# A change to a kernel

A Trainium2 kernel in Tile. Each change is traced through the code before it is run; then its result is given, and at the end why.

## The inputs

From the reference program:

~~~python
D_MODEL = 2048
BATCH = 1
SEQ = 256
DEPTH = 1
D_MIX = D_MODEL
MLSTM_WIDTH = D_MIX // 2
MLSTM_HEADS = 4
MLSTM_HEAD_DIM = MLSTM_WIDTH // MLSTM_HEADS
MLSTM_CHUNK = 128
CONV_WIDTH = 4
S5_WIDTH = D_MIX - MLSTM_WIDTH
S5_GROUP = 16
S5_GROUPS = S5_WIDTH // S5_GROUP
S5_STATE = 64
S5_DT_MIN = 1e-3
S5_DT_MAX = 1e-1
PEER_HEADS = 8
PEER_NKEYS = 128
PEER_EXPERTS = PEER_NKEYS * PEER_NKEYS
PEER_TOPK = 16
PEER_QDIM = 256
PEER_BLOCK = 128
RMS_EPS = 1e-6
N_IN = 4 * MLSTM_WIDTH + 2 * MLSTM_HEADS + S5_WIDTH
HEAD_DIM = 128
SB_HEADS = 6
SB_BLOCK = 128
DIL_GROUPS = ((128, 1), (512, 4), (2048, 16))
DIL_HEADS_PER_GROUP = 2
DIL_HEADS = DIL_HEADS_PER_GROUP * len(DIL_GROUPS)
GLA_HEADS = 4
GLA_DK = 128
GLA_DV = 256
GLA_GATE_RANK = 16
GLA_GATE_TAU = 16.0
GLA_CHUNK = 64
N_BRANCH = 3
D_FF = -(-8 * D_MODEL // (3 * 256)) * 256
N_MOD = 6
EPS = 1e-6
SB_W = SB_HEADS * HEAD_DIM
DIL_W = DIL_HEADS * HEAD_DIM
DIL_OUT_W = DIL_HEADS_PER_GROUP * HEAD_DIM
def setup_inputs(seed=0):
    out = dict(first_inputs(seed))
    for name, value in second_inputs(seed + 1).items():
        if name != "x":
            out[name + "_2"] = value
    return out
def setup_inputs(seed=0):
    import zlib
    import numpy as np
    out = dict(_drawn_inputs(seed))
    spreads = {}
    factors = {'s5_lambda_re': 47.088,
     'norm1_gain_2': 8.0,
     'norm2_gain_2': 8.0,
     'sb_q_gain_2': 34.215,
     'sb_k_gain_2': 30.419,
     'dil_q_gain_2': 8.0,
     'dil_k_gain_2': 8.0,
     'b_gla_a_2': 8.0,
     'gla_out_gain_2': 8.0}
    for name, (base, spread) in spreads.items():
        noise = np.random.default_rng([zlib.crc32(name.encode()), seed]).standard_normal(out[name].shape)
        drawn = base * np.exp(spread * noise) if base else spread * noise
        out[name] = __import__('jax').numpy.asarray(drawn.astype(out[name].dtype))
    for name, factor in factors.items():
        out[name] = (out[name] * factor).astype(out[name].dtype)
    return out
~~~

## The kernel

This version passes the check below. Parts that the changes do not touch are left out, as marked.

~~~python
import math
from contextlib import ExitStack, contextmanager
import numpy as np
import concourse.bass as bass
import concourse.bacc as bacc
import concourse.tile as tile
from concourse import mybir
from concourse.bass_utils import run_bass_kernel_spmd
F32 = mybir.dt.float32
F32R = mybir.dt.float32r
BF16 = mybir.dt.bfloat16
I32 = mybir.dt.int32
U32 = mybir.dt.uint32
U8 = mybir.dt.uint8
AF = mybir.ActivationFunctionType
OP = mybir.AluOpType
AX = mybir.AxisListType
PSUM = bass.MemoryType.PSUM
DRAM = bass.MemoryType.DRAM
D = 2048
T = 256
KD = D // 128
EPS = 1e-6
NEG = -1e30
RC = 1024
MW = 1024
S5G, S5P, S5H = 64, 64, 16
# ... lines 28 to 33 stand in the diff
    for n in widths:
        out.append(w[:, o:o + n].reshape(k // 128, 128, n).transpose(1, 0, 2).ravel())
        o += n
    assert o == w.shape[1]
    return np.concatenate(out)
def cols(v):
    v = np.asarray(v)
    return np.ascontiguousarray(v.reshape(-1, 128).T)
def rows(v):
    v = np.asarray(v).reshape(1, -1)
    return np.ascontiguousarray(np.broadcast_to(v, (128, v.shape[1])))
def layout(inp):
    a = {k: np.asarray(v) for k, v in inp.items()}
    o = {}
    o["x"] = a["x"][0]
    g1, w = a["norm1_g"][0], a["w_in"][0]
    q, k, v, og, gt, u = np.split(w, [MW, 2 * MW, 3 * MW, 4 * MW, 4 * MW + 8], axis=1)
    w2 = np.concatenate([u, gt, q[:, :512], k[:, :512], v[:, :512], og[:, :512],
                         q[:, 512:], k[:, 512:], v[:, 512:], og[:, 512:]], axis=1)
    o["w_in"] = pack(w2, W_IN_TILES)
# ... lines 54 to 75 left out
    o["peer_u"] = pack(a["peer_u"][0].reshape(128, 128, D).transpose(2, 1, 0).reshape(D, -1), [512] * 32)
# ... lines 77 to 84 left out
    gates = gates.reshape(D, 3, 4, 512)
# ... lines 86 to 88 left out
    wf = a["w_ffn_in_2"][0].reshape(D, 2, 22, 256).transpose(0, 2, 1, 3).reshape(D, -1)
# ... lines 90 to 92 left out
    o["vecs2"] = np.concatenate([cols(a["norm1_gain_2"][0]), cols(a["norm2_gain_2"][0]), cols(a["b_ada_2"][0])] + hg,
# ... lines 94 to 97 left out
class Kern:
    def __init__(self, tc, A, ctx):
        self.tc, self.nc, self.A, self.ctx = tc, tc.nc, A, ctx
        self.side = [[], []]
    def pool(self, name, bufs=1, space=None):
        return self.ctx.enter_context(self.tc.tile_pool(name=name, bufs=bufs, space=space) if space is not None
                                      else self.tc.tile_pool(name=name, bufs=bufs))
    def dump(self, name, ap):
        if name in self.A:
            self.nc.sync.dma_start(self.A[name], ap)
    def add_side(self, gen, q=0):
        self.side[q].append(gen)
    def step(self, n=1):
        for q in self.side:
            for _ in range(n):
# ... lines 113 to 118 left out
    def drain(self):
        while any(self.side):
            self.step()
    def setup(self):
# ... lines 123 to 144 left out
        nc.sync.dma_start(self.vecs, self.A["vecs"])
# ... lines 146 to 148 left out
    def stream(self, raws, sc, splits):
        old = getattr(self, "st", None), getattr(self, "stp", None)
        with self.tc.tile_pool(name="stream", bufs=1) as st:
# ... lines 152 to 154 left out
    def raw(self, src, n):
        r = self.st.tile([128, RC], F32, name="raw", bufs=self.stp[0])
        self.nc.sync.dma_start(r[:, :n], src)
        return r
    def split(self, r, n):
        nc = self.nc
        _, sc, bufs = self.stp
# ... lines 162 to 166 left out
    def gemm(self, wname, widths, KT, xh, xl, cb, steps=1, base=0):
        nc, w = self.nc, self.A[wname]
        off = base
        sc = self.stp[1]
        for i, wn in enumerate(widths):
            P = [self.psG.tile([128, 512], F32, name="g") for _ in range(2)]
            per = RC // wn
            sub = max(1, sc // wn)
            for k0 in range(0, KT, per):
# ... lines 176 to 178 left out
                for j0 in range(0, kn, sub):
                    jn = min(sub, kn - j0)
                    h, l = self.split(r[:, j0 * wn:(j0 + jn) * wn], jn * wn)
                    for j in range(jn):
                        k = k0 + j0 + j
                        hs, ls = h[:, j * wn:(j + 1) * wn], l[:, j * wn:(j + 1) * wn]
                        for tb in range(2):
                            t = slice(tb * 128, tb * 128 + 128)
                            o = P[tb][:, :wn]
                            nc.tensor.matmul(o, xl[:, k, t], hs, start=k == 0, stop=False)
                            nc.tensor.matmul(o, xh[:, k, t], hs, start=False, stop=False)
                            nc.tensor.matmul(o, xh[:, k, t], ls, start=False, stop=k == KT - 1)
# ... lines 191 to 195 left out
        V = self.nc.vector
# ... lines 197 to 203 left out
        V.tensor_tensor(t, r, r, op=OP.mult)
        V.tensor_tensor(t, t, v, op=OP.mult)
        V.tensor_scalar(t, t, -0.5, 1.5, op0=OP.mult, op1=OP.add)
        V.tensor_tensor(r, r, t, op=OP.mult)
        return r
    def transpose4(self, src_aps):
        p = self.bank()
        for i, s in enumerate(src_aps):
            self.nc.tensor.transpose(p[:, i * 128:(i + 1) * 128], s, self.ident)
        return p
    def norm_T(self, X, xh, xl, work, gain, shift=None):
        nc = self.nc
        for tb in range(2):
            sq = work.tile([128, D], F32, name="nsq", bufs=1)
            ss = work.tile([128, 1], F32, name="nss", bufs=2)
            nc.scalar.activation(sq, X[tb], AF.Square, accum_out=ss)
            r = self.rstd(work, ss, D)
            nc.vector.tensor_scalar(sq, X[tb], r, None, op0=OP.mult)
            t = slice(tb * 128, tb * 128 + 128)
            for q in range(4):
                p = self.transpose4([sq[:, (4 * q + i) * 128:(4 * q + i + 1) * 128] for i in range(4)])
                for i in range(4):
                    k = 4 * q + i
                    pi = p[:, i * 128:(i + 1) * 128]
                    g = gain[:, k:k + 1]
                    if shift is None:
                        nc.scalar.activation(xh[:, k, t], pi, AF.Copy, scale=g)
                        nc.vector.scalar_tensor_tensor(xl[:, k, t], pi, g, xh[:, k, t].bitcast(F32),
                                                       op0=OP.mult, op1=OP.subtract)
                    else:
                        s = shift[:, k:k + 1]
                        v = work.tile([128, 128], F32, name="nv", bufs=2)
                        nc.vector.tensor_scalar(v, pi, g, s, op0=OP.mult, op1=OP.add)
                        nc.scalar.activation(xh[:, k, t], v, AF.Copy)
                        nc.vector.tensor_tensor(xl[:, k, t], v, xh[:, k, t].bitcast(F32), op=OP.subtract)
    def s5_params(self, p):
        nc = self.nc
        prm = p.tile([128, 96 + 2048], F32, name="s5prm")
        nc.sync.dma_start(prm, self.A["s5p"])
        lre, lim, ldt = (prm[:, i * 32:(i + 1) * 32] for i in range(3))
        br, bi, cr, ci = (prm[:, 96 + i * 512:96 + (i + 1) * 512].rearrange("p (m h) -> p m h", m=32) for i in range(4))
# ... lines 245 to 248 left out
        V = nc.vector
        dt, mag, th = sm(), sm(), sm()
        nc.scalar.activation(dt, ldt, AF.Exp)
        V.tensor_tensor(mag, lre, dt, op=OP.mult)
        V.tensor_tensor(th, lim, dt, op=OP.mult)
# ... lines 254 to 257 left out
        V.tensor_scalar(k, k, MAGIC, None, op0=OP.subtract)
# ... lines 259 to 274 left out
        V.tensor_tensor(ar, mag, cs, op=OP.mult)
        V.tensor_tensor(ai, mag, sn, op=OP.mult)
        den, t1, t2, fr, fi, am = sm(), sm(), sm(), sm(), sm(), sm()
        V.tensor_tensor(den, lre, lre, op=OP.mult)
        V.tensor_tensor(t1, lim, lim, op=OP.mult)
        V.tensor_tensor(den, den, t1, op=OP.add)
        V.reciprocal(den, den)
        V.tensor_scalar(am, ar, 1.0, None, op0=OP.subtract)
        yield
        V.tensor_tensor(t1, am, lre, op=OP.mult)
        V.tensor_tensor(t2, ai, lim, op=OP.mult)
        V.tensor_tensor(t1, t1, t2, op=OP.add)
        V.tensor_tensor(fr, t1, den, op=OP.mult)
        V.tensor_tensor(t1, ai, lre, op=OP.mult)
        V.tensor_tensor(t2, am, lim, op=OP.mult)
        V.tensor_tensor(t1, t1, t2, op=OP.subtract)
        V.tensor_tensor(fi, t1, den, op=OP.mult)
# ... lines 292 to 310 left out
        V.tensor_copy(cpad[:, 0, :, :16], cr)
        V.tensor_scalar(cpad[:, 1, :, :16], ci, -1.0, None, op0=OP.mult)
        yield
        self.s5 = dict(pw=pw, fr=fr, fi=fi, br=br, bi=bi, cr=cr, ci=ci, cpad=cpad)
# ... lines 315 to 320 left out
    def s5_half(self, p, s, uT=None):
        nc, V, q5 = self.nc, self.nc.vector, self.s5
        pw = q5["pw"]
        ms = slice(16 * s, 16 * s + 16)
# ... lines 325 to 327 left out
        def cmul(dst_r, dst_i, xr, xi, yr, yi):
            bc = lambda z: z[:, :, None].to_broadcast([128, 16, 16])
# ... lines 330 to 345 left out
        for hf in range(2):
            pr = slice(hf * 64, hf * 64 + 64)
            b = self.bank()
            for n4 in range(4):
                for gr in range(4):
                    m = (4 * s + n4) * 4 + gr
                    o = b[gr * 32:gr * 32 + 32, n4 * 128:(n4 + 1) * 128]
                    for r in range(2):
                        nc.tensor.matmul(o, cpad[pr, r, m, :], GB[pr, r, m - 16 * s].rearrange("p j h -> p (j h)"),
                                         start=r == 0, stop=r == 1, skip_group_check=True,
                                         tile_position=(hf * 64, gr * 32))
# ... lines 357 to 361 left out
            q = hf * 2 + s
            dr = p.tile([128, 16, 16], F32, name="s5dr", bufs=1)
            nc.gpsimd.dma_start(dr.rearrange("p g o -> p (g o)"), self.A["s5d"][:, q * 256:(q + 1) * 256])
            V.tensor_tensor(dr, dr, self.dm[:, None, :].to_broadcast([128, 16, 16]), op=OP.mult)
# ... lines 366 to 380 left out
        for q in (2 * s, 2 * s + 1):
            b = self.bank()
            bv = b.rearrange("p (mq r hf x) -> p mq r hf x", mq=2, r=2, hf=2)
            for mq2 in range(2):
# ... lines 385 to 391 left out
                for hf in range(2):
                    for gr in range(4):
                        g = hf * 32 + mq * 4 + gr
                        nc.tensor.matmul(bv[gr * 32:gr * 32 + 32, mq2, :, hf, :], U[:, g, :],
                                         gt[:, gr, :, hf * 64:hf * 64 + 64], start=True, stop=True,
# ... lines 397 to 407 left out
    def s5_main(self, p, ys):
        nc, V = self.nc, self.nc.vector
        U, Vt = self.U, self.Vt
        pw, cr, ci = self.s5["pw"], self.s5["cr"], self.s5["ci"]
        E = nc.gpsimd
        G2s = {}
        def make_g2(s):
            ms = slice(16 * s, 16 * s + 16)
# ... lines 416 to 418 left out
            bc = lambda z: z[:, ms, None].to_broadcast([128, 16, 16])
            for i in range(8):
                xr, xi = pw[:, i, 0], pw[:, i, 1]
                E.tensor_tensor(tA, bc(xr), cr[:, ms], op=OP.mult)
# ... lines 423 to 425 left out
                E.tensor_tensor(tB, bc(xi), cr[:, ms], op=OP.mult)
# ... lines 427 to 441 left out
        for s in range(2):
# ... lines 443 to 445 left out
            for hf in range(2):
                q = hf * 2 + s
# ... lines 448 to 453 left out
                for n4 in range(4):
                    mq = s * 4 + n4
                    for gr in range(4):
                        g = hf * 32 + mq * 4 + gr
# ... lines 458 to 460 left out
                pr = slice(hf * 64, hf * 64 + 64)
                for n4 in range(4):
                    for gr in range(4):
                        m = (s * 4 + n4) * 4 + gr
                        o = b[gr * 32:gr * 32 + 32, n4 * 128:(n4 + 1) * 128]
                        for r in range(2):
                            nc.tensor.matmul(o, S[pr, :, r, m], G2[pr, r, m - 16 * s].rearrange("p i o -> p (i o)"),
                                             start=False, stop=r == 1, skip_group_check=True,
                                             tile_position=(hf * 64, gr * 32))
                h4 = hf * 8 + s * 4
# ... lines 471 to 485 left out
        nc.gpsimd.dma_start(glu.rearrange("p a b c -> p (a b c)"), self.A["glu"])
# ... lines 487 to 496 left out
    def mlstm_gates(self, p, gt):
        nc, V = self.nc, self.nc.vector
# ... lines 499 to 504 left out
        V.tensor_scalar(lf, x, 0.0, None, op0=OP.min)
        V.tensor_tensor(lf, lf, e, op=OP.subtract)
# ... lines 507 to 516 left out
        for c in range(2):
            pt = self.transpose4([r[:, c, h:h + 1].to_broadcast([128, 128]) for h in range(4)])
            rr = p.tile([128, 512], F32, name=f"mg_row{c}")
            nc.scalar.activation(rr, pt, AF.Copy)
            self.rrow.append(rr)
# ... lines 522 to 524 left out
        V.tensor_scalar(mu, mu, 0.0, None, op0=OP.max)
# ... lines 526 to 532 left out
        V.tensor_scalar(cm, self.jp, 0.0, NEG, op0=OP.is_gt, op1=OP.mult)
        self.cm = cm
        yield
    def mlstm_head(self, p, h, qT, kT, V1, hm):
        nc, V = self.nc, self.nc.vector
# ... lines 538 to 549 left out
        for c in range(2):
            t = slice(c * 128, c * 128 + 128)
# ... lines 552 to 597 left out
    def phase_a(self):
        nc, V, A = self.nc, self.nc.vector, self.A
        with ExitStack() as ex:
            xh = self.act.tile([128, KD, T], F32R, name="xh")
            xl = self.act.tile([128, KD, T], F32R, name="xl")
            with self.tc.tile_pool(name="pa0", bufs=1) as p0:
                X = []
                for tb in range(2):
                    x = p0.tile([128, D], F32, name=f"X{tb}")
                    nc.sync.dma_start(x, A["x"][tb * 128:(tb + 1) * 128, :])
                    X.append(x)
                self.norm_T(X, xh, xl, p0, self.vecs[:, 0:16])
            s5 = ex.enter_context(self.tc.tile_pool(name="s5", bufs=1))
# ... lines 611 to 615 left out
            nc.sync.dma_start(bg, A["b_gates"])
            self.add_side(self.s5_params(s5))
# ... lines 618 to 628 left out
            off = self.gemm("w_in", W_IN_TILES[:3], KD, xh, xl, cb_u, steps=1)
            self.dump("d_uT", uT.rearrange("p g j c -> p (g j c)"))
            self.add_side(self.s5_half(s5, 0, uT))
            self.add_side(self.s5_half(s5, 1))
            self.add_side(self.s5_main(s5, ys))
            self.add_side(self.mlstm_gates(mp, gt), 1)
# ... lines 635 to 638 left out
            def cb(i, P):
                half, kind = divmod(i, 4)
                if kind == 3:
# ... lines 642 to 644 left out
                    return self.add_side(fin(half, og), 1)
                if kind == 2:
# ... lines 647 to 650 left out
                    for h in range(2):
                        self.add_side(self.mlstm_head(mp, half * 2 + h, cur[0], cur[1], V1, hm), 1)
# ... lines 653 to 673 left out
            self.gemm("w_in", W_IN_TILES[3:], KD, xh, xl, cb, steps=2, base=off)
            self.drain()
            self.dump("d_ys", ys.rearrange("p a b -> p (a b)"))
            self.dump("d_hm", hm[1])
            mix_h = self.act.tile([128, KD, T], F32R, name="xh")
            mix_l = self.act.tile([128, KD, T], F32R, name="xl")
            nc.scalar.activation(mix_h[:, 8:16], ys, AF.Copy)
            V.tensor_tensor(mix_l[:, 8:16], ys, mix_h[:, 8:16].bitcast(F32), op=OP.subtract)
            for q in range(2):
                for tb in range(2):
                    z = hm[tb][:, q * 512:(q + 1) * 512]
                    b = self.transpose4([z[:, n * 128:(n + 1) * 128] for n in range(4)])
                    t = slice(tb * 128, tb * 128 + 128)
                    for n in range(4):
                        k = q * 4 + n
                        g = self.vecs[:, 48 + k:49 + k]
                        bn = b[:, n * 128:(n + 1) * 128]
                        nc.scalar.activation(mix_h[:, k, t], bn, AF.Copy, scale=g)
                        V.scalar_tensor_tensor(mix_l[:, k, t], bn, g, mix_h[:, k, t].bitcast(F32),
                                               op0=OP.mult, op1=OP.subtract)
        return mix_h, mix_l
    def mixer_out(self, X, mix_h, mix_l):
        nc, V, A = self.nc, self.nc.vector, self.A
        for tb in range(2):
            nc.sync.dma_start(X[tb], A["x"][tb * 128:(tb + 1) * 128, :])
        def cb_out(i, P):
            for tb in range(2):
                xs = X[tb][:, i * 512:(i + 1) * 512]
                V.tensor_tensor(xs, xs, P[tb], op=OP.add)
# ... lines 703 to 720 stand in the diff
        nc.sync.dma_start(sk.rearrange("p a b -> p (a b)"), A["subk"])
        v16, i16 = self.v16, self.i16
        def topk(sc, tb, hp):
            v, ix = v16[:, tb, hp], i16[:, tb, hp]
            V.max(v[:, 0:8], sc)
            V.max_index(ix[:, 0:8], v[:, 0:8], sc)
            s2 = p.tile([128, 128], F32, name="sc2", bufs=2)
            V.match_replace(s2, v[:, 0:8], sc, -3.0e38)
            V.max(v[:, 8:16], s2)
            V.max_index(ix[:, 8:16], v[:, 8:16], s2)
        def tops(i, tb, sc):
            for n in range(4):
                topk(sc[:, n * 128:(n + 1) * 128], tb, i * 4 + n)
                yield
        def cb(i, P):
            for tb in range(2):
                s = p.tile([128, 512], F32, name="pev", bufs=2)
                nc.scalar.activation(s, P[tb], AF.Copy)
                b = self.transpose4([s[:, n * 128:(n + 1) * 128] for n in range(4)])
                qt = p.tile([128, 512], F32, name="pqt", bufs=2)
# ... lines 741 to 747 left out
                self.add_side(tops(i, tb, sc))
        self.gemm("wq", [512] * 4, KD, xh, xl, cb)
    def peer_choose(self, ws):
        nc, V = self.nc, self.nc.vector
# ... lines 752 to 762 left out
        for tb in range(2):
# ... lines 764 to 770 left out
            for i0, ni, nj in self.CAND:
                for dst, src in ((cs, vv), (ce, fi)):
                    V.tensor_tensor(dst[:, :, o:o + ni * nj].rearrange("p h (i j) -> p h i j", i=ni),
                                    src[:, 0, :, i0:i0 + ni, None].to_broadcast([128, 8, ni, nj]),
                                    src[:, 1, :, None, 0:nj].to_broadcast([128, 8, ni, nj]), op=OP.add)
# ... lines 776 to 790 left out
            for h in range(8):
                oh = w(16, 50)
                V.tensor_tensor(oh, self.iota[:, None, 0:50].to_broadcast([128, 16, 50]),
                                pf[:, h, :, None].to_broadcast([128, 16, 50]), op=OP.is_equal)
                V.tensor_tensor(oh, oh, ce[:, h, None, :].to_broadcast([128, 16, 50]), op=OP.mult)
# ... lines 796 to 807 left out
            V.tensor_tensor(tv, tv, mx[:, :, None].to_broadcast([128, 8, 16]), op=OP.subtract)
# ... lines 809 to 811 left out
            V.tensor_tensor(tv, tv, mx[:, :, None].to_broadcast([128, 8, 16]), op=OP.mult)
            yield
            b = self.transpose4([ef[:, 0], ef[:, 1], tv.rearrange("p h k -> p (h k)")])
            t = slice(tb * 128, tb * 128 + 128)
# ... lines 816 to 819 left out
    def peer_u(self, p, AT, xh, xl):
        nc, V = self.nc, self.nc.vector
# ... lines 822 to 836 left out
        self.gemm("peer_u", [512] * 32, KD, xh, xl, cb)
        self.drain()
    def peer_gates(self, AT):
        nc, V, E = self.nc, self.nc.vector, self.nc.gpsimd
        O1 = self.v16.rearrange("p a b c -> p (a b c)").rearrange("p (n t i) -> p n t i", n=2, t=2)
        O2 = self.i16.rearrange("p a b c -> p (a b c)").bitcast(F32).rearrange("p (n t i) -> p n t i", n=2, t=2)
        io = self.iota[:, None, :].to_broadcast([128, 2, 128])
        for t0 in range(0, T, 4):
            b = self.bank()
            for n in range(2):
                t = slice(t0 + 2 * n, t0 + 2 * n + 2)
                bc = lambda z: z[:, t, None].to_broadcast([128, 2, 128])
# ... lines 849 to 868 left out
    def peer_v(self, p, AT, steps=1):
        nc, V = self.nc, self.nc.vector
        P = [[(self.psG if n < 2 else self.psS).tile([128, 512], F32, name="g" if n < 2 else "b") for n in range(4)]
             for tb in range(2)]
        v = self.A["peer_v"]
        sc = self.stp[1]
        for i2 in range(128):
# ... lines 876 to 879 left out
            for hf in range(D // RC):
                r = self.raw(bass.AP(tensor=v.tensor, offset=v.offset + i2 * D + hf * RC,
                                     ap=[[128 * D, 128], [1, RC]]), RC)
                for s0 in range(0, RC, sc):
                    h, l = self.split(r[:, s0:s0 + sc], sc)
                    for n2 in range(sc // 512):
                        hs, ls = h[:, n2 * 512:(n2 + 1) * 512], l[:, n2 * 512:(n2 + 1) * 512]
                        n = (hf * RC + s0) // 512 + n2
                        for tb in range(2):
                            o = P[tb][n]
                            t = slice(tb * 128, tb * 128 + 128)
                            nc.tensor.matmul(o, w[:, 1, t], hs, start=i2 == 0, stop=False)
                            nc.tensor.matmul(o, w[:, 0, t], hs, start=False, stop=False)
                            nc.tensor.matmul(o, w[:, 0, t], ls, start=False, stop=i2 == 127)
                self.step(steps)
        self.drain()
        return P
    def phase_b(self, pa_out):
        nc, V, A = self.nc, self.nc.vector, self.A
        tp = self.tc.tile_pool
        with tp(name="pb", bufs=1) as p:
            self.i1T, self.i2T, self.wT = (p.tile([128, T], F32, name=f"p{n}T") for n in range(3))
            self.v16 = p.tile([128, 2, 16, 16], F32, name="v16")
            self.i16 = p.tile([128, 2, 16, 16], U32, name="i16")
# ... lines 904 to 916 stand in the diff
                self.peer_scores(px, xh, xl)
                self.drain()
            with tp(name="pu", bufs=1) as pu, self.stream(4, 512, 3):
                AT = pu.tile([128, 2, T, 64], F32, name="AT")
                self.add_side(self.peer_choose(AT[:, 1].rearrange("p a b -> p (a b)")))
                self.add_side(self.peer_gates(AT))
                self.peer_u(pu, AT, xh, xl)
# ... lines 924 to 930 stand in the diff
                    nc.gpsimd.dma_start(h1[:, tb], self.h1d[tb * 128:(tb + 1) * 128])
                for tb in range(2):
                    for n in range(4):
                        z = h1[:, tb, n * 512:(n + 1) * 512]
                        V.tensor_tensor(z, z, P[tb][n], op=OP.add)
        def final_norm(p):
            X = []
            fg = self.act.tile([128, 2, D], F32, name="xl")
            nc.gpsimd.dma_start(fg[:, 0], A["fg_row"])
            for tb in range(2):
                x = p.tile([128, D], F32, name=f"X{tb}")
                ss = p.tile([128, 1], F32, name="fss", bufs=2)
                nc.scalar.activation(fg[:, 1], h1[:, tb], AF.Square, accum_out=ss)
                r = self.rstd(p, ss, D, "frs")
                V.scalar_tensor_tensor(x, h1[:, tb], r, fg[:, 0], op0=OP.mult, op1=OP.mult)
                X.append(x)
# ... lines 947 to 971 stand in the diff
    def masks(self, p):
        nc, V = self.nc, self.nc.vector
        jp = self.jp
        self.sbm = p.tile([128, 384], F32, name="sbm")
        V.memset(self.sbm, 1.0)
        for c in (0, 2):
            V.tensor_scalar(self.sbm[:, c * 128:(c + 1) * 128], jp, 0.0, None, op0=OP.is_gt)
        self.tris = p.tile([128, 128], F32, name="tris")
        V.tensor_scalar(self.tris, jp, 0.0, None, op0=OP.is_lt)
        di = p.tile([128, 384], I32, name="T5")
        V.tensor_scalar(di[:, 0:128], jp, -1.0, None, op0=OP.mult)
        V.tensor_scalar(di[:, 128:256], jp, -1.0, 128.0, op0=OP.mult, op1=OP.add)
        V.tensor_scalar(di[:, 256:384], jp, -1.0, None, op0=OP.mult)
        df = p.tile([128, 384], F32, name="hsq")
        V.tensor_copy(df, di)
        yield
        self.dbias = []
        for g, dil in enumerate((1, 4, 16)):
            m = p.tile([128, 384], F32, name="w0", bufs=2)
            V.tensor_scalar(m, df, 0.0, NEG, op0=OP.is_lt, op1=OP.mult)
# ... lines 992 to 1003 left out
            for hh in range(2):
# ... lines 1005 to 1007 left out
                self.dbias.append(b)
# ... lines 1009 to 1013 left out
        V.tensor_tensor(ii, ii, jj, op=OP.bitwise_xor)
# ... lines 1015 to 1017 left out
        V.tensor_scalar(m2, jp, 0.0, 1000.0, op0=OP.is_lt, op1=OP.mult)
        V.tensor_tensor(xf, xf, m2, op=OP.add)
        self.glm = []
        for lv in range(-1, 6):
            m = p.tile([128, 128], U8, name=f"glm{lv + 1}")
            V.tensor_scalar(m, xf, float(2 ** (lv + 1)), None, op0=OP.is_lt)
            self.glm.append(m)
# ... lines 1025 to 1028 left out
    def headnorm(self, p, s, n):
        nc, V = self.nc, self.nc.vector
# ... lines 1031 to 1036 left out
        V.tensor_tensor(sv, sv, r[:, :, None].to_broadcast([128, n, 128]), op=OP.mult)
    def sb_head(self, p, h):
        nc, V = self.nc, self.nc.vector
# ... lines 1040 to 1051 left out
        V.scalar_tensor_tensor(lb, z, 0.0, e, op0=OP.min, op1=OP.subtract)
        V.tensor_tensor(z, lb, z, op=OP.subtract)
        V.tensor_tensor(z, z, self.sbm, op=OP.mult)
# ... lines 1055 to 1061 left out
        V.tensor_tensor(lb, lb, self.sbm, op=OP.mult)
# ... lines 1063 to 1067 left out
        self.put_ob(h, slice(0, 256), b[:, 0:256])
        yield
    def put_ob(self, k, t, src, scale=None):
        nc, V = self.nc, self.nc.vector
# ... lines 1072 to 1078 left out
    def dil_pair(self, p, hh):
        nc, V = self.nc, self.nc.vector
# ... lines 1081 to 1083 left out
        for g in range(3):
# ... lines 1085 to 1092 left out
            for tb, s in enumerate((slice(0, 128), slice(128, 384))):
# ... lines 1094 to 1096 left out
            for tb, s in enumerate((slice(0, 128), slice(128, 384))):
# ... lines 1098 to 1100 left out
            E.append(e)
# ... lines 1102 to 1105 left out
        V.tensor_tensor(lse, lse, m[:, None, :].to_broadcast([128, 3, 2]), op=OP.subtract)
# ... lines 1107 to 1109 left out
        V.tensor_tensor(sm, sm, m[:, None, :].to_broadcast([128, 3, 2]), op=OP.mult)
        V.reciprocal(sm, sm)
        V.tensor_tensor(sm, sm, lse, op=OP.mult)
        yield
        pts = []
        for g in range(3):
            e = E[g]
            for tb, s in enumerate((slice(0, 128), slice(128, 384))):
# ... lines 1118 to 1121 left out
            pts.append(pt)
# ... lines 1123 to 1128 left out
        self.put_ob(6 + hh, slice(0, 256), o[:, 0:256])
        yield
    def gla(self, p, aT):
        nc, V, E = self.nc, self.nc.vector, self.nc.gpsimd
        wa = p.tile([16, 512], F32, name="T5")
        nc.gpsimd.dma_start(wa, self.A["w_gla_a"])
        ba = p.tile([128, 512], F32, name="hsq")
        nc.gpsimd.dma_start(ba, self.A["b_gla_a"])
# ... lines 1137 to 1157 left out
        caus = self.tri[:, None, :].to_broadcast([128, 4, 128])
        def pairs(blocks, qe, ke, mask):
            for bi, (jb, ib) in blocks:
# ... lines 1161 to 1170 left out
                else:
                    V.copy_predicated(SC[:, bi], mask[:, None, :].to_broadcast([128, 4, 128]), bv)
        diag = ((0, (0, 0)), (1, (1, 1)))
        C4 = C.rearrange("p h (n c) -> p h n c", c=64)
        for lv in (7, 6, 5, 4, 3, 2, 1, 0):
# ... lines 1176 to 1178 left out
            if lv < 6:
                hb = 2 ** lv
                for h in range(4):
                    cv = C[:, h].rearrange("p (n c) -> p n c", c=2 * hb)
                    V.tensor_tensor(Dt[:, h].rearrange("p (n c) -> p n c", c=2 * hb), cv,
                                    cv[:, :, hb - 1:hb].to_broadcast([128, T // (2 * hb), 2 * hb]), op=OP.subtract)
                V.scalar_tensor_tensor(Dt, Dt, -1.0, Dt, op0=OP.mult, op1=OP.min)
            else:
                D4 = Dt.rearrange("p h (n c) -> p h n c", c=64)
                last = lambda n: C4[:, :, n, 63:64].to_broadcast([128, 4, 64])
# ... lines 1189 to 1219 left out
                sq = p.tile([128, 256], F32, name="w0", bufs=2)
                ss = p.tile([128, 1], F32, name="gss", bufs=2)
                nc.scalar.activation(sq, b[:, :256], AF.Square, accum_out=ss)
                r = self.rstd(p, ss, 256, "grs")
                V.tensor_scalar(o, b[:, :256], r, None, op0=OP.mult)
                yield
    def gla_out(self, half, rg):
        nc, V = self.nc, self.nc.vector
        for tb in range(2):
            z = self.oG[:, tb, half * 512:(half + 1) * 512]
            V.tensor_tensor(z, z, rg[:, tb], op=OP.mult)
            b = self.transpose4([z[:, n * 128:(n + 1) * 128] for n in range(4)])
            for n in range(4):
                self.put_ob(8 + half * 4 + n, slice(tb * 128, tb * 128 + 128), b[:, n * 128:(n + 1) * 128],
                            self.v2[:, 132 + n % 2:133 + n % 2])
            yield
    def phase_c(self, get_x):
        nc, V, A = self.nc, self.nc.vector, self.A
        tp = self.tc.tile_pool
# ... lines 1239 to 1244 stand in the diff
                for tb in range(2):
# ... lines 1246 to 1252 stand in the diff
                self.obl = w.tile([128, 16, T], F32R, name="obl")
                self.gqk = w.tile([128, 12, T], F32, name="T1")
                self.vgla = w.tile([128, 2, 1024], F32, name="T2")
                self.oG = w.tile([128, 2, 1024], F32, name="oG")
                aT = w.tile([16, T], F32, name="aT")
                for _ in self.masks(w):
                    pass
                def heads(P, n, dst, h0, gains):
                    for tb in range(2):
                        s = w.tile([128, 512], F32, name="pev", bufs=2)
                        nc.scalar.activation(s[:, :n * 128], P[tb][:, :n * 128], AF.Copy)
                        self.headnorm(w, s[:, :n * 128], n)
                        b = self.transpose4([s[:, i * 128:(i + 1) * 128] for i in range(n)])
                        for i in range(n):
                            nc.scalar.activation(dst[:, h0 + i, tb * 128:(tb + 1) * 128], b[:, i * 128:(i + 1) * 128],
                                                 AF.Copy, scale=gains(h0 + i))
                sbg = lambda h: self.v2[:, 128 + h // 6:129 + h // 6]
                dlg = lambda h: self.v2[:, 130 + h // 6:131 + h // 6]
                def qk_cols(P, c0, n, h0, scale):
# ... lines 1272 to 1277 left out
                def cb(i, P):
# ... lines 1279 to 1290 left out
                    elif i < 5:
                        for tb in range(2):
                            nc.scalar.activation(self.vgla[:, tb, (i - 3) * 512:(i - 2) * 512], P[tb], AF.Copy)
                        if i == 4:
                            self.add_side(self.gla(w, aT))
# ... lines 1296 to 1300 left out
                    elif i < 10:
                        wd = 512 if i == 8 else 256
                        for tb in range(2):
                            nc.scalar.activation(self.vsb[:, tb, (i - 8) * 512:(i - 8) * 512 + wd], P[tb][:, :wd], AF.Copy)
                        for h in (range(4), range(4, 6))[i - 8]:
                            self.add_side(self.sb_head(w, h))
                    elif i < 13:
                        if i == 10:
                            self.dqk = w.tile([128, 12, T], F32, name="T1")
                            self.vdil = w.tile([128, 2, 768], F32, name="T2")
                        heads(P, 4, self.dqk, 4 * (i - 10), dlg)
                    elif i < 15:
                        wd = 512 if i == 13 else 256
                        for tb in range(2):
                            nc.scalar.activation(self.vdil[:, tb, (i - 13) * 512:(i - 13) * 512 + wd], P[tb][:, :wd],
                                                 AF.Copy)
                        if i == 14:
                            for hh in range(2):
                                self.add_side(self.dil_pair(w, hh))
                    else:
                        if i == 15:
                            self.rg = w.tile([128, 2, 2, 512], F32, name="T3")
                        rg = self.rg[:, i - 15]
# ... lines 1324 to 1329 stand in the diff
                yb = []
                for n in range(4):
                    gates = w.tile([128, 2, 3, 512], F32, name=("T1", "T3")[n % 2])
                    def cb_g(i, P):
                        for tb in range(2):
                            nc.scalar.activation(gates[:, tb, i], P[tb], AF.Sigmoid)
                    self.gemm("w_gates", [512] * 3, KD, xh, xl, cb_g, base=n * 3 * D * 512)
                    if n == 0:
                        self.drain()
                        yb = [w.tile([128, 4, 512], F32, name=nm) for nm in ("T2", "oG")]
                        self.dump("d_ob", self.obh.rearrange("p a b -> p (a b)").bitcast(F32))
                    for br, (k0, kn) in enumerate(((0, 6), (6, 2), (8, 8))):
                        def cb_b(i, P):
                            for tb in range(2):
                                g = gates[:, tb, br]
                                y = yb[n // 2][:, n % 2 * 2 + tb]
                                if br == 0:
                                    V.tensor_tensor(y, g, P[tb], op=OP.mult)
                                else:
                                    V.tensor_tensor(g, g, P[tb], op=OP.mult)
# ... lines 1350 to 1352 left out
                yh = self.act.tile([128, KD, T], F32R, name="xh")
                yl = self.act.tile([128, KD, T], F32R, name="xl")
                for n in range(4):
                    for tb in range(2):
                        t = slice(tb * 128, tb * 128 + 128)
                        b = self.transpose4([yb[n // 2][:, n % 2 * 2 + tb, i * 128:(i + 1) * 128] for i in range(4)])
                        bv = b.rearrange("p (k t) -> p k t", k=4)
                        nc.scalar.activation(yh[:, 4 * n:4 * n + 4, t], bv, AF.Copy)
                        V.tensor_tensor(yl[:, 4 * n:4 * n + 4, t], bv, yh[:, 4 * n:4 * n + 4, t].bitcast(F32),
                                        op=OP.subtract)
            px = ex2.enter_context(tp(name="px2", bufs=1))
            X = [px.tile([128, D], F32, name=f"X{tb}") for tb in range(2)]
            for tb in range(2):
                nc.gpsimd.dma_start(X[tb], x2d[tb * 128:(tb + 1) * 128])
            with tp(name="po", bufs=1) as p:
                gr = self.gate_row(p, 0)
                def cb_o(i, P):
                    for tb in range(2):
                        s = slice(i * 512, (i + 1) * 512)
                        y = p.tile([128, 512], F32, name="oy", bufs=2)
                        V.tensor_tensor(y, gr[:, s], P[tb], op=OP.mult)
                        V.tensor_tensor(X[tb][:, s], X[tb][:, s], y, op=OP.add)
# ... lines 1375 to 1381 stand in the diff
                fh = p.tile([128, FT, T], F32R, name="fh")
                fl = p.tile([128, FT, T], F32R, name="fl")
                def cb_f(i, P):
                    for tb in range(2):
                        t = slice(tb * 128, tb * 128 + 128)
                        s = p.tile([128, 256], F32, name="fs", bufs=2)
                        nc.scalar.activation(s, P[tb][:, 0:256], AF.Silu)
                        V.tensor_tensor(s, s, P[tb][:, 256:512], op=OP.mult)
                        b = self.transpose4([s[:, n * 128:(n + 1) * 128] for n in range(2)])
                        bv = b[:, :256].rearrange("p (k t) -> p k t", k=2)
# ... lines 1392 to 1398 stand in the diff
                        s = slice(i * 512, (i + 1) * 512)
                        y = p.tile([128, 512], F32, name="oy", bufs=2)
                        V.tensor_tensor(y, gr[:, s], P[tb], op=OP.mult)
                        V.tensor_tensor(y, X[tb][:, s], y, op=OP.add)
                        nc.gpsimd.dma_start(A["out"][tb * 128:(tb + 1) * 128, s], y)
                self.gemm("w_ffn_out", [512] * 4, FT, fh, fl, cb_z)
def build(tc, A, phases="abc"):
    with ExitStack() as ctx:
        k = Kern(tc, A, ctx)
        k.setup()
        k.h1d = k.dram.tile([T, D], F32, name="h1d")
        if "a" in phases:
            with k.stream(4, 1024, 2):
                pa = k.phase_a()
        else:
            pa = None
        if phases == "a":
            with tc.tile_pool(name="px", bufs=1) as px, k.stream(4, 1024, 2):
                k.mixer_out([px.tile([128, D], F32, name=f"X{tb}") for tb in range(2)], *pa)
            return k.dump("out", k.h1d)
        if "b" in phases:
# ... lines 1420 to 1426 stand in the diff
                for tb in range(2):
                    k.nc.sync.dma_start(X[tb], A["x2"][tb * 128:(tb + 1) * 128])
                return X
        if "c" in phases:
            k.phase_c(X)
        else:
            with tc.tile_pool(name="pz", bufs=1) as p:
                X = X(p)
                for tb in range(2):
                    k.nc.sync.dma_start(A["out"][tb * 128:(tb + 1) * 128], X[tb])
_CACHE = {}
def kernel(**inputs):
    arrays = layout(inputs)
    nc = bacc.Bacc("TRN2", target_bir_lowering=False, num_devices=1)
    A = {k: nc.dram_tensor(f"in_{k}", v.shape, mybir.dt.from_np(v.dtype), kind="ExternalInput").ap()
         for k, v in arrays.items()}
    A["out"] = nc.dram_tensor("out_0", (T, D), F32, kind="ExternalOutput").ap()
    with tile.TileContext(nc) as tc:
        build(tc, A)
    r = run_bass_kernel_spmd(nc, [{f"in_{k}": v for k, v in arrays.items()}], core_ids=[0])
    return r.results[0]["out_0"].reshape(1, T, D)
~~~

## The check

Each version is built for the chip and then run in the instruction-level simulator with its race detector on. The run must end, and the outputs must be finite and agree with the reference within bounds. A version can fail by a data race, a semaphore race, a deadlock, NaN or inf, wrong values, a read of memory that it has not written, or a refusal by the build. The simulator fills memory that was never written with NaN and refuses most reads of bytes that still belong to an earlier tile. Tile gives a tile its slot at its first write; tiles of one tag take their slots in the order in which the code first writes them, while other ready work may be reordered; a deadlock over slots is found when the kernel is built. The race detector takes semaphore waits and drains, with what follows from them, as order. Queue order serves between TensorE's matmuls and transposes, except in the row-tile case below; on another engine it does not order a compute instruction's write after an earlier compute instruction's read, whatever the distance. It also counts as data races, when nothing orders them, two engines on one PSUM bank and 32-partition quadrant, reads included; two matmuls from different row tiles of one tiling mode into one bank and quadrant; and two Pool instructions in which different Q7 cores both read or both write the same 16 partitions, the cores being counted from each operand's start partition. A wait on an engine's compute instruction covers its earlier compute instructions. Most reads of SBUF or PSUM bytes last written under another tensor's name are refused, padding included.

## Change 1, to the kernel above

~~~diff
--- before.py
+++ after.py
@@ -28,6 +28,7 @@
 W_IN_TILES = [512, 256, 264] + [512] * 8
 W2_TILES = [272, 256] + [512] * 3 + [512] * 3 + [512, 256] + [512] * 3 + [512, 256] + [512] * 2
 FT = 44
+ADA = (24, 109, 160)
 def pack(w, widths):
     k = w.shape[0]
     out, o = [], 0
@@ -703,18 +704,18 @@
                 nc.gpsimd.dma_start(self.h1d[tb * 128:(tb + 1) * 128, i * 512:(i + 1) * 512], xs)
         self.gemm("w_out", [512] * 4, KD, mix_h, mix_l, cb_out)
     CAND = ((0, 1, 16), (1, 1, 8), (2, 1, 5), (3, 1, 4), (4, 1, 3), (5, 3, 2), (8, 8, 1))
-    def ada(self, z, j0, j1):
+    def ada(self, cr, j0, j1, every=1):
         nc = self.nc
-        cr, jk = z[:, 0], z[:, 1, 0:RC]
         nc.gpsimd.dma_start(cr, bass.AP(tensor=self.A["c"].tensor, offset=self.A["c"].offset, ap=[[0, 128], [1, D]]))
         nc.scalar.activation(cr, cr, AF.Silu)
         w = self.A["w_ada"]
         for j in range(j0, j1):
             nb, hf = divmod(j, 2)
             r = self.raw(w[nb * 128:(nb + 1) * 128, hf * RC:(hf + 1) * RC], RC)
-            nc.vector.scalar_tensor_tensor(jk, r, 1.0, cr[:, hf * RC:(hf + 1) * RC], op0=OP.mult, op1=OP.mult,
+            nc.vector.scalar_tensor_tensor(r, r, 1.0, cr[:, hf * RC:(hf + 1) * RC], op0=OP.mult, op1=OP.mult,
                                            accum_out=self.macc[:, j:j + 1])
-            yield
+            for _ in range(every):
+                yield
     def peer_scores(self, p, xh, xl):
         nc, V, A = self.nc, self.nc.vector, self.A
         sk = p.tile([128, 2, 128], F32, name="sk")
@@ -904,13 +905,13 @@
             with tp(name="px", bufs=1) as px, self.stream(4, 1024, 2):
                 X = [px.tile([128, D], F32, name=f"X{tb}") for tb in range(2)]
                 if pa_out is not None:
-                    self.add_side(self.ada(px.tile([128, 2, D], F32, name="adaw"), 0, 60), 1)
+                    self.add_side(self.ada(px.tile([128, D], F32, name="adac"), 0, ADA[0], 2), 1)
                     self.mixer_out(X, *pa_out)
                 else:
                     for tb in range(2):
                         nc.sync.dma_start(X[tb], A["h1"][tb * 128:(tb + 1) * 128])
                         nc.gpsimd.dma_start(self.h1d[tb * 128:(tb + 1) * 128], X[tb])
-                    self.add_side(self.ada(px.tile([128, 2, D], F32, name="adaw"), 0, 60), 1)
+                    self.add_side(self.ada(px.tile([128, D], F32, name="adac"), 0, ADA[0], 2), 1)
                 xh = self.act.tile([128, KD, T], F32R, name="xh")
                 xl = self.act.tile([128, KD, T], F32R, name="xl")
                 self.norm_T(X, xh, xl, px, self.vecs[:, 16:32])
@@ -924,7 +925,7 @@
                 for n, z in enumerate((self.i1T, self.i2T, self.wT)):
                     self.dump(f"d_p{n}", z)
                 self.dump("d_AT", AT.rearrange("p a b c -> p (a b c)"))
-                self.add_side(self.ada(self.act.tile([128, 2, D], F32, name="xl"), 60, 192), 1)
+                self.add_side(self.ada(self.act.tile([128, D], F32, name="xl"), ADA[0], ADA[1], 3), 1)
                 P = self.peer_v(pu, AT, steps=1)
                 h1 = self.act.tile([128, 2, D], F32, name="xh")
                 for tb in range(2):
@@ -947,25 +948,30 @@
             return X
         return final_norm
     def modulation(self):
-        nc, V = self.nc, self.nc.vector
+        nc = self.nc
         p = self.xp
-        v2 = self.v2 = p.tile([128, 32 + 96 + 6], F32, name="vecs2")
-        nc.gpsimd.dma_start(v2, self.A["vecs2"])
-        mod = p.tile([128, 96], F32, name="mod")
+        self.v2 = p.tile([128, 32 + 96 + 6], F32, name="vecs2")
+        nc.gpsimd.dma_start(self.v2, self.A["vecs2"])
+        self.modt = p.tile([128, 96], F32, name="mod")
+    def mod(self, i):
+        V = self.nc.vector
+        s = slice(16 * i, 16 * i + 16)
+        m = self.modt[:, s]
         mv = self.macc.rearrange("p (n h) -> p n h", h=2)
-        V.tensor_tensor(mod, mv[:, :, 0], mv[:, :, 1], op=OP.add)
-        V.tensor_tensor(mod, mod, v2[:, 32:128], op=OP.add)
-        self.mod = [mod[:, i * 16:(i + 1) * 16] for i in range(6)]
-        self.gain = []
-        for i in range(2):
-            g = p.tile([128, 16], F32, name=f"gain{i}")
-            V.tensor_scalar(g, self.mod[3 * i + 1], 1.0, None, op0=OP.add)
-            V.tensor_tensor(g, g, v2[:, i * 16:(i + 1) * 16], op=OP.mult)
-            self.gain.append(g)
+        V.tensor_tensor(m, mv[:, s, 0], mv[:, s, 1], op=OP.add)
+        V.tensor_tensor(m, m, self.v2[:, 32 + 16 * i:48 + 16 * i], op=OP.add)
+        return m
+    def gain(self, i):
+        V = self.nc.vector
+        m = self.mod(3 * i + 1)
+        V.tensor_scalar(m, m, 1.0, None, op0=OP.add)
+        V.tensor_tensor(m, m, self.v2[:, i * 16:(i + 1) * 16], op=OP.mult)
+        return m
     def gate_row(self, p, i):
         g = p.tile([128, D], F32, name="grow")
+        m = self.mod(3 * i + 2)
         for q in range(4):
-            b = self.transpose4([self.mod[3 * i + 2][:, 4 * q + n:4 * q + n + 1].to_broadcast([128, 128])
+            b = self.transpose4([m[:, 4 * q + n:4 * q + n + 1].to_broadcast([128, 128])
                                  for n in range(4)])
             self.nc.scalar.activation(g[:, q * 512:(q + 1) * 512], b, AF.Copy)
         return g
@@ -1239,6 +1245,7 @@
         self.xp = self.pool("xp")
         x2d = self.dram.tile([T, D], F32, name="x2d")
         self.modulation()
+        self.adat = self.xp.tile([128, D], F32, name="adac")
         with self.stream(4, 1024, 2), ExitStack() as ex2:
             with tp(name="pn", bufs=1) as pn:
                 X = get_x(pn)
@@ -1246,7 +1253,7 @@
                     nc.gpsimd.dma_start(x2d[tb * 128:(tb + 1) * 128], X[tb])
                 xh = self.act.tile([128, KD, T], F32R, name="xh")
                 xl = self.act.tile([128, KD, T], F32R, name="xl")
-                self.norm_T(X, xh, xl, pn, self.gain[0], self.mod[0])
+                self.norm_T(X, xh, xl, pn, self.gain(0), self.mod(0))
             with ExitStack() as ex:
                 w = ex.enter_context(tp(name="pat", bufs=1))
                 self.obh = w.tile([128, 16, T], F32R, name="obh")
@@ -1324,6 +1331,7 @@
                         for tb in range(2):
                             nc.scalar.activation(rg[:, tb], P[tb], AF.Silu)
                         self.add_side(self.gla_out(i - 15, rg))
+                self.add_side(self.ada(self.adat, ADA[1], ADA[2], 4), 1)
                 self.gemm("w_in_2", W2_TILES, KD, xh, xl, cb)
                 yh = yl = None
                 bases = (0, 768 * D, 1024 * D)
@@ -1375,7 +1383,7 @@
                 self.gemm("w_out_2", [512] * 4, KD, yh, yl, cb_o)
                 xh = self.act.tile([128, KD, T], F32R, name="xh")
                 xl = self.act.tile([128, KD, T], F32R, name="xl")
-                self.norm_T(X, xh, xl, p, self.gain[1], self.mod[3])
+                self.norm_T(X, xh, xl, p, self.gain(1), self.mod(3))
                 for tb in range(2):
                     self.dump(f"d_x{tb}", X[tb])
             with tp(name="pf", bufs=1) as p:
@@ -1392,7 +1400,9 @@
                         h = fh[:, 2 * i:2 * i + 2, t]
                         nc.scalar.activation(h, bv, AF.Copy)
                         V.tensor_tensor(fl[:, 2 * i:2 * i + 2, t], bv, h.bitcast(F32), op=OP.subtract)
+                self.add_side(self.ada(self.adat, ADA[2], 192, 4), 1)
                 self.gemm("w_ffn_in", [512] * 22, KD, xh, xl, cb_f)
+                self.drain()
                 gr = self.gate_row(p, 1)
                 def cb_z(i, P):
                     for tb in range(2):
@@ -1420,7 +1430,7 @@
             X = k.phase_b(pa)
         else:
             with k.stream(4, 1024, 2):
-                for _ in k.ada(k.act.tile([128, 2, D], F32, name="xl"), 0, 192):
+                for _ in k.ada(k.act.tile([128, D], F32, name="xl"), 0, ADA[1]):
                     pass
             def X(p):
                 X = [p.tile([128, D], F32, name=f"X{tb}") for tb in range(2)]
~~~

### Trace

1. The diff in order.
 - `ADA = (24, 109, 160)` adds the split points.
 - `ada` takes a [128, D] tile `cr`, drops `jk`, writes the product back into the `raw` tile `r`, and yields `every` times per trip.
 - `phase_b` uses tag `adac` in `px` (8 KiB in place of 16), trips 0..23, queue 1. A second call uses `act` tag `xl`, trips 24..108, three yields each.
 - `modulation` only loads `vecs2` and names `modt` [128, 96].
 - `mod(i)`, `gain(i)` and `gate_row` compute 16-column slices when called.
 - `phase_c` adds `adat` (8 KiB, pool `xp`), used for trips 109..159 beside `w_in_2` and 160..191 beside `w_ffn_in`, followed by `self.drain()`.
 - The build's other branch runs trips 0..108.

2. Which `macc` columns does each `mod(i)` need? `mv` has n = 0..95 and h = 0..1, and `s` is 16i..16i+15, so the columns are 32i..32i+31. That gives mod(0) 0..31, mod(1) 32..63, mod(2) 64..95, mod(3) 96..127, mod(4) 128..159, mod(5) 160..191. Trip `j` writes `self.macc[:, j:j + 1]`.

3. First readers: `self.norm_T(X, xh, xl, pn, self.gain(0), self.mod(0))` reads 0..63. Trips 0..23 are emitted by the `self.drain()` after `peer_scores`. Trips 24..108 are emitted by the `self.drain()` inside `peer_v`. All 109 columns are therefore written in code before this read, and Tile tracks the read after write on `macc`.

4. Pace in `peer_v`: `self.step(steps)` stands inside the `hf` loop, so there are 128 × 2 = 256 steps against 85 × 3 = 255 yields. The last trip, j = 108, is requested near step 253. Any remainder goes to the drain.

5. `gate_row(p, 0)` calls mod(2), columns 64..95, which are below 109 and so already written.

6. `self.gain(1), self.mod(3)` read 128..159 and 96..127. Trips 109..159 need 51 × 4 = 204 yields. Full-width tiles give KT/per = 16/2 = 8 trips each, so 17 tiles give about 136 or fewer steps, and the gates GEMM at n = 0 gives 24 more. Could trips be left over? Yes, at least 44 yields; `if n == 0: self.drain()` emits them before `w_out_2` and before `gain(1)`. Column 159 is written first.

7. `gate_row(p, 1)` reads 160..191. The 32 × 4 = 128 yields fit in the 22 × 8 = 176 steps of `w_ffn_in`, and `self.drain()` stands in front of the call.

8. Is the in-place `r` legal? `scalar_tensor_tensor(r, r, 1.0, cr[...], accum_out=...)` has input and output at identical addresses with the same step. Two SBUF tensor inputs rule out the two-port modes that break partial overlaps, according to the Trainium skill's VectorE page. Both inputs start at partition 0. The accumulator is fp32 in SBUF, as before. The sum is of the same products.

9. Slot of `raw` (4 buffers): each `ada` tile is written by DMA and then read and written by one VectorE instruction, after which nothing uses it. The next holder waits for that release. The VectorE instruction depends on its DMA, on `cr` and on `macc` only. With code order as the order of first writes, earlier GEMM tiles are consumed by splits already emitted. No cycle forms from this hold.

10. `cr` in `peer_v`: `act` tag `xl` is first written at the first step, after `peer_u` has finished with the old `xl`. `fg` takes the tag later in `final_norm`, after the drain has emitted all 85 readers. The tile is [128, D] and its DMA fills all D columns; each trip reads `hf * RC` to `+RC`, at most 2048. No unwritten byte is read.

11. `adat` is written twice: a DMA and a Silu for trips 109..159, then again for 160..191. The second DMA is a write after VectorE reads of the same tile; it is issued on gpsimd from code inside Tile, which adds the wait. The first generator is finished by the drain at n = 0, before the second starts, so the two never alternate. The second DMA reloads raw `c`, so Silu is not applied twice.

12. Is `self.mod` or `self.gain` still indexed as a list? Printed uses are all calls now. Lines left out cannot be checked; `heads` uses `self.v2` through `sbg` and `dlg`.

13. Does `gain(i)` damage a modulation value? It rewrites slice 3i+1 of `modt`. Slices 3i and 3i+2 are separate, and slice 3i+1 is requested only by `gain(i)`. Values: (m + 1) × v2[16i..], equal to the former `gain`. The bias columns 32+16i..48+16i match the former 32:128.

14. `modt` is written in slices and read only in those slices, so uninitialised columns stay unread. `xp` stays open in `self.ctx` until the end, so `adat` and `modt` outlive `pat`, `px2`, `po` and `pf`. Operands are SBUF, fp32, [128, 16]; `mv[:, s, 0]` has step 2 along the free dimension.

15. `every` in `phase_b`: 24 × 2 = 48 yields against 32 steps in `w_out` plus 32 in `wq`. `px` and its stream stay open until the drain has passed.

16. Space: phase B shrinks by 8 KiB in `px`. Phase C grows by 8 KiB. For `pf`: fh and fl 88 KiB, `act` 32, X 16, stream at about 32 (split lines are left out), `grow` 8, `fs` 2, `oy` 4, together 182; with `adac` 190, plus small constants. The Trainium skill gives about 208 KiB usable, so this stage appears to fit. For `pat`, the printed tiles are obh and obl 32, T1 12, T2 8, oG 8, T3 12, aT 1, `pev` 4, `dbias` about 9, masks and `w0`, T5, `hsq` about 10, so near 96. With stream 32, `act` 32 and `xp` 9 this is about 170 plus constants. Tiles of `gla`, `sb_head` and `dil_pair` are left out, so the total cannot be formed; about 30 KiB remains for them. This stays open as a possible refusal.

17. Weighing: each `macc` column is written before its reader, the reused tiles are ordered by Tile, and the arithmetic is unchanged. The riskiest new access is the `gain(1)` read of columns 128..159, closed by the `self.drain()` at n == 0. The remaining doubt is the 8 KiB beside `pat`, where a refusal for space would come first. The forecast is a pass.

Verdict before the run: it passes the check (chance of passing: 82 in 100).

### Result

The version passed the check.

## Why change 1 passed

A near version read memory that it had not written, or went out of bounds:

~~~text
RuntimeError: Attempt to read data for sbuf tensor macc_81 (id: 12) accessed memory that's partially uninitialized
~~~

From that version to this one (the hunks that bear on the fault; 6 others are left out):

~~~diff
--- before.py
+++ after.py
@@ -29,4 +29,5 @@
 W2_TILES = [272, 256] + [512] * 3 + [512] * 3 + [512, 256] + [512] * 3 + [512, 256] + [512] * 2
 FT = 44
+ADA = (24, 109, 160)
 def pack(w, widths):
     k = w.shape[0]
@@ -926,5 +926,5 @@
                     self.dump(f"d_p{n}", z)
                 self.dump("d_AT", AT.rearrange("p a b c -> p (a b c)"))
-                self.add_side(self.ada(self.act.tile([128, 2, D], F32, name="xl"), 60, 124, 4), 1)
+                self.add_side(self.ada(self.act.tile([128, D], F32, name="xl"), ADA[0], ADA[1], 3), 1)
                 P = self.peer_v(pu, AT, steps=1)
                 h1 = self.act.tile([128, 2, D], F32, name="xh")
@@ -949,23 +949,28 @@
         return final_norm
     def modulation(self):
-        nc, V = self.nc, self.nc.vector
+        nc = self.nc
         p = self.xp
-        v2 = self.v2 = p.tile([128, 32 + 96 + 6], F32, name="vecs2")
-        nc.gpsimd.dma_start(v2, self.A["vecs2"])
-        mod = p.tile([128, 96], F32, name="mod")
+        self.v2 = p.tile([128, 32 + 96 + 6], F32, name="vecs2")
+        nc.gpsimd.dma_start(self.v2, self.A["vecs2"])
+        self.modt = p.tile([128, 96], F32, name="mod")
+    def mod(self, i):
+        V = self.nc.vector
+        s = slice(16 * i, 16 * i + 16)
+        m = self.modt[:, s]
         mv = self.macc.rearrange("p (n h) -> p n h", h=2)
-        V.tensor_tensor(mod, mv[:, :, 0], mv[:, :, 1], op=OP.add)
-        V.tensor_tensor(mod, mod, v2[:, 32:128], op=OP.add)
-        self.mod = [mod[:, i * 16:(i + 1) * 16] for i in range(6)]
-        self.gain = []
-        for i in range(2):
-            g = p.tile([128, 16], F32, name=f"gain{i}")
-            V.tensor_scalar(g, self.mod[3 * i + 1], 1.0, None, op0=OP.add)
-            V.tensor_tensor(g, g, v2[:, i * 16:(i + 1) * 16], op=OP.mult)
-            self.gain.append(g)
+        V.tensor_tensor(m, mv[:, s, 0], mv[:, s, 1], op=OP.add)
+        V.tensor_tensor(m, m, self.v2[:, 32 + 16 * i:48 + 16 * i], op=OP.add)
+        return m
+    def gain(self, i):
+        V = self.nc.vector
+        m = self.mod(3 * i + 1)
+        V.tensor_scalar(m, m, 1.0, None, op0=OP.add)
+        V.tensor_tensor(m, m, self.v2[:, i * 16:(i + 1) * 16], op=OP.mult)
+        return m
     def gate_row(self, p, i):
         g = p.tile([128, D], F32, name="grow")
+        m = self.mod(3 * i + 2)
         for q in range(4):
-            b = self.transpose4([self.mod[3 * i + 2][:, 4 * q + n:4 * q + n + 1].to_broadcast([128, 128])
+            b = self.transpose4([m[:, 4 * q + n:4 * q + n + 1].to_broadcast([128, 128])
                                  for n in range(4)])
             self.nc.scalar.activation(g[:, q * 512:(q + 1) * 512], b, AF.Copy)
@@ -1248,5 +1254,5 @@
                 xh = self.act.tile([128, KD, T], F32R, name="xh")
                 xl = self.act.tile([128, KD, T], F32R, name="xl")
-                self.norm_T(X, xh, xl, pn, self.gain[0], self.mod[0])
+                self.norm_T(X, xh, xl, pn, self.gain(0), self.mod(0))
             with ExitStack() as ex:
                 w = ex.enter_context(tp(name="pat", bufs=1))
@@ -1326,4 +1332,5 @@
                             nc.scalar.activation(rg[:, tb], P[tb], AF.Silu)
                         self.add_side(self.gla_out(i - 15, rg))
+                self.add_side(self.ada(self.adat, ADA[1], ADA[2], 4), 1)
                 self.gemm("w_in_2", W2_TILES, KD, xh, xl, cb)
                 yh = yl = None
@@ -1377,5 +1384,5 @@
                 xh = self.act.tile([128, KD, T], F32R, name="xh")
                 xl = self.act.tile([128, KD, T], F32R, name="xl")
-                self.norm_T(X, xh, xl, p, self.gain[1], self.mod[3])
+                self.norm_T(X, xh, xl, p, self.gain(1), self.mod(3))
                 for tb in range(2):
                     self.dump(f"d_x{tb}", X[tb])
@@ -1394,5 +1401,7 @@
                         nc.scalar.activation(h, bv, AF.Copy)
                         V.tensor_tensor(fl[:, 2 * i:2 * i + 2, t], bv, h.bitcast(F32), op=OP.subtract)
+                self.add_side(self.ada(self.adat, ADA[2], 192, 4), 1)
                 self.gemm("w_ffn_in", [512] * 22, KD, xh, xl, cb_f)
+                self.drain()
                 gr = self.gate_row(p, 1)
                 def cb_z(i, P):
~~~

The decisive rule, shown by the check's message, is that most reads may not cover bytes never written. The easiest break was a modulation read running ahead of its `macc` columns.

The near version ran `ada` over 0..59 and 60..123 only. `modulation` then read every column through `mv[:, :, 0]` and `mv[:, :, 1]`, so 124..191 (68 columns) had no writer. This fits "accessed memory that's partially uninitialized" on `macc_81`. The message names only the tensor, so the instruction, likely the first `tensor_tensor` there, is inferred.

Here `V.tensor_tensor(m, mv[:, s, 0], mv[:, s, 1], op=OP.add)` reads only columns 32i..32i+31, at the time of use. Trips 0..108 end in the `self.drain()` of `peer_v`, before `gain(0)`, `mod(0)` and `mod(2)` read 0..95. Trips 109..159 are forced out by `if n == 0: self.drain()`, before `gain(1)` and `mod(3)` read 96..159. Trips 160..191 are followed by `self.drain()` before `gate_row(p, 1)` reads them. The old kernel was safe because its second call ran 60..191 before `modulation`.

The in-place product is sound too: input and output coincide exactly. The Trainium skill's VectorE page gives no two-port mode to an instruction with two tensor inputs.

On a chip. No chip run of this version is shown, and a pass in the simulator leaves that open.

The trace in hindsight. The forecast was right. Steps 2, 3, 5, 6 and 7 decided it, pairing each `mod(i)` slice with the drain before it.

Step 6's bounds hold: W2_TILES has 17 tiles, 13 of them 512 wide, giving 104 + 12 + 6 = 122 steps if each `k0` trip steps once, so 58 of the 204 yields remain after the 24 gate steps, against its "at least 44 yields".

Step 16's "about 30 KiB remains" guesses the constants: 208 - 170 leaves 38 before them, and they are left out. The build settles that space doubt. The step counts of steps 6, 7 and 15 also rest on left-out `gemm` lines, but the drains make those counts harmless.

To carry over. When work that fills an accumulator column by column is spread over later phases, map each reader's column range to the trips that write it, and find the drain that forces the last such trip to be emitted before the read.
